# A change to a kernel

A Trainium2 kernel in raw Bass. Each change is traced through the code before it is run; then its result is given, and at the end why.

## The inputs

From the reference program:

~~~python
D_MODEL = 1024
BATCH = 1
SEQ = 512
DEPTH = 2
HEAD_DIM = 64
A_HEADS = 8
A_WIDTH = A_HEADS * HEAD_DIM
DILATED_PATTERNS = ((128, 1), (512, 4), (2048, 16))
DIL_BLOCK = 128
DIFF_HEADS = 4
DIFF_QK_WIDTH = 2 * DIFF_HEADS * HEAD_DIM
DIFF_V_DIM = 2 * HEAD_DIM
DIFF_V_WIDTH = DIFF_HEADS * DIFF_V_DIM
Q_BLOCK = 128
ATT_IN_WIDTH = 3 * A_WIDTH + 2 * DIFF_QK_WIDTH + DIFF_V_WIDTH
ATT_MIX_WIDTH = A_WIDTH + DIFF_V_WIDTH
ROPE_THETA = 10000.0
HGRN_EXPAND = 128
HGRN_HEADS = D_MODEL // HGRN_EXPAND
HGRN_KEY_DIM = HGRN_EXPAND
HGRN_VAL_DIM = D_MODEL // HGRN_HEADS
HGRN_FORGET_WIDTH = HGRN_HEADS * HGRN_KEY_DIM
HGRN_VAL_WIDTH = HGRN_HEADS * HGRN_VAL_DIM
REC_IN_WIDTH = 2 * HGRN_FORGET_WIDTH + 2 * HGRN_VAL_WIDTH
REC_MIX_WIDTH = HGRN_VAL_WIDTH
HGRN_CHUNK = 64
FFN_HIDDEN = (8 * D_MODEL + 3 * 256 - 1) // (3 * 256) * 256
N_ATT_LAYERS = (DEPTH + 1) // 2
N_REC_LAYERS = DEPTH // 2
NORM_EPS = 1e-6
NEG_INF = -1e30
_drawn_inputs = setup_inputs
def setup_inputs(seed: int = 0) -> dict:
    key = jax.random.key(seed)
    ks = jax.random.split(key, 12)
    def dense(k, shape, fan_in):
        return jax.random.normal(k, shape, jnp.float32) * fan_in ** -0.5
    x = jax.random.normal(ks[0], (BATCH, SEQ, D_MODEL), jnp.float32)
    norm_gains = 1.0 + 0.05 * jax.random.normal(ks[1], (DEPTH, 4, D_MODEL), jnp.float32)
    att_w_in = dense(ks[2], (N_ATT_LAYERS, D_MODEL, ATT_IN_WIDTH), D_MODEL)
    att_lambda = 0.1 * jax.random.normal(ks[3], (N_ATT_LAYERS, 4, HEAD_DIM), jnp.float32)
    att_subln = 1.0 + 0.05 * jax.random.normal(ks[4], (N_ATT_LAYERS, DIFF_V_DIM), jnp.float32)
    att_w_out = dense(ks[5], (N_ATT_LAYERS, ATT_MIX_WIDTH, D_MODEL), ATT_MIX_WIDTH)
    rec_w_in = dense(ks[6], (N_REC_LAYERS, D_MODEL, REC_IN_WIDTH), D_MODEL)
    rec_lower_bounds = 0.5 * jax.random.normal(ks[7], (N_REC_LAYERS, HGRN_FORGET_WIDTH), jnp.float32)
    rec_gnorm = 1.0 + 0.05 * jax.random.normal(ks[8], (N_REC_LAYERS, HGRN_VAL_DIM), jnp.float32)
    rec_w_out = dense(ks[9], (N_REC_LAYERS, REC_MIX_WIDTH, D_MODEL), REC_MIX_WIDTH)
    ffn_w_in = dense(ks[10], (DEPTH, D_MODEL, 2 * FFN_HIDDEN), D_MODEL)
    ffn_w_out = dense(ks[11], (DEPTH, FFN_HIDDEN, D_MODEL), FFN_HIDDEN)
    return {'x': x, 'norm_gains': norm_gains, 'att_w_in': att_w_in, 'att_lambda': att_lambda,
            'att_subln': att_subln, 'att_w_out': att_w_out, 'rec_w_in': rec_w_in,
            'rec_lower_bounds': rec_lower_bounds, 'rec_gnorm': rec_gnorm, 'rec_w_out': rec_w_out,
            'ffn_w_in': ffn_w_in, 'ffn_w_out': ffn_w_out}
def setup_inputs(seed=0):
    import zlib
    import numpy as np
    out = dict(_drawn_inputs(seed))
    spreads = {}
    factors = {'att_lambda': 6.858}
    for name, (base, spread) in spreads.items():
        noise = np.random.default_rng([zlib.crc32(name.encode()), seed]).standard_normal(out[name].shape)
        drawn = base * np.exp(spread * noise) if base else spread * noise
        out[name] = jnp.asarray(drawn.astype(out[name].dtype))
    for name, factor in factors.items():
        out[name] = (out[name] * factor).astype(out[name].dtype)
    return out
~~~

## The kernel

This version passes the check below. Parts that the changes do not touch are left out, as marked.

~~~python
from contextlib import ExitStack
import numpy as np
import concourse.bass as bass
from concourse import mybir
P = 128
F32 = mybir.dt.float32
F32R = mybir.dt.float32r
U8 = mybir.dt.uint8
ALU = mybir.AluOpType
ACT = mybir.ActivationFunctionType
AXX = mybir.AxisListType.X
D = 1024
T = 512
KT = D // P
TT = T // P
HD = 64
SCALE = HD ** -0.5
# ... lines 18 to 27 left out
ATT_IN = 0
ATT_OUT = ATT_IN + 12
FFN_IN = (ATT_OUT + 4, ATT_OUT + 4 + 22 + 12 + 16 + 4)
FFN_OUT = (FFN_IN[0] + 22, FFN_IN[1] + 22)
REC_IN = FFN_OUT[0] + 12
# ... lines 33 to 35 left out
class Steps:
    def __init__(self, sem, names):
        self.sem, self.names, self.k = sem, names, 0
        self.at = {n: k + 1 for k, n in enumerate(names)}
        assert len(self.at) == len(names)
    def wait(self, eng, name, i=0):
        eng.wait_ge(self.sem, i * len(self.names) + self.at[name])
# ... lines 43 to 46 left out
def trunk(nc, x, norm_gains, att_w_in, att_lambda, att_subln, att_w_out, rec_w_in,
          rec_lower_bounds, rec_gnorm, rec_w_out, ffn_w_in, ffn_w_out,
          cos_t, sin_t, mask_a, mask_b, ident_in, level_masks, out):
    with ExitStack() as ctx:
        def sb(name, shape, dt=F32):
            return ctx.enter_context(nc.sbuf_tensor(name, shape, dt))
        def sem(name):
            return ctx.enter_context(nc.semaphore(name))
        def phase(*items):
            with ExitStack() as e:
                return [e.enter_context(nc.sbuf_tensor(n, s, d)) for n, s, d in items]
        bank = [ctx.enter_context(nc.psum_tensor(f"bank{i}", [P, T], F32)) for i in range(8)]
        xres = sb("xres", [P, KT, T])
        act_hi = sb("act_hi", [P, KT, T], F32R)
        (act_lo,) = phase(("act_lo", [P, KT, T], F32R))
        mix_ffn = sb("mix_ffn", [P, KT, T])
# ... lines 63 to 66 left out
        ones = sb("ones", [P, P])
# ... lines 68 to 71 left out
        rB = sb("rB", [P, T])
        rM = sb("rM", [P, T])
        rT = sb("rT", [P, TT])
        ln_tmp = sb("ln_tmp", [P, T])
        lnT_tmp = sb("lnT_tmp", [P, TT])
        sq_ring = sb("sq_ring", [P, 2, T])
        xsq = sb("xsq", [P, T])
        (msq,) = (sb("msq", [P, T]),)
        (rope, vtok, qk_st, mskA, mskB, cosr, sinr, rtmp, prob, probT, rsum, nmax, rinv, oss,
         lam_s) = phase(
             ("rope", [P, 4, 2, 2, T], F32), ("vtok", [P, TT, D], F32),
             ("qk_st", [P, 2, 2, T], F32), ("mskA", [P, T], F32), ("mskB", [P, T], F32),
             ("cosr", [P, T], F32), ("sinr", [P, T], F32), ("rtmp", [P, 4, T], F32),
             ("prob", [P, 8, T], F32), ("probT", [P, 2, T], F32),
             ("rsum", [P, 4, 4], F32), ("nmax", [P, 4, 4], F32), ("rinv", [P, 4, 4], F32),
             ("oss", [P, 3, TT], F32), ("lam_s", [P, 8], F32))
# ... lines 88 to 93 stand in the diff
        (mix_att,) = phase(("mix_att", [P, KT, T], F32))
        hid_hi, hid_lo, f_g, f_u = phase(
            ("hid_hi", [P, FT, T], F32R), ("hid_lo", [P, FT, T], F32R),
            ("f_g", [P, 2, T], F32), ("f_u", [P, T], F32))
        (y_out,) = phase(("y_out", [P, TT, D], F32))
        (rv, rmask, rzero, lb, ro, b_sb, e_sb, m_sb, qb_sb, ke_sb, keT, att, state, r_sq,
         r_rs, ebl, q_sb, k_sb) = phase(
             ("rv", [P, TT, D], F32), ("rmask", [P, NL, P], U8),
             ("rzero", [P, 2 * T], F32), ("lb", [P, 5, 8], F32), ("ro", [P, TT, D], F32),
             ("b_sb", [P, 2, T], F32), ("e_sb", [P, 2, 2, T], F32),
             ("m_sb", [P, 4, 2, T], F32), ("qb_sb", [P, 2, T], F32), ("ke_sb", [P, 2, T], F32),
             ("keT", [P, 2, 3, P], F32), ("att", [P, 2, T], F32), ("state", [P, 2, 3, P], F32),
             ("r_sq", [P, T], F32), ("r_rs", [P, 3, 8, TT], F32), ("ebl", [P, 2, TT], F32),
             ("q_sb", [P, 2, T], F32), ("k_sb", [P, 2, T], F32))
        (mix_rec,) = phase(("mix_rec", [P, KT, T], F32))
        gate, og = phase(
            ("_rv", [P, TT, D], F32), ("_rm", [P, NL, P], U8), ("_rz", [P, 2 * T], F32),
            ("_lb", [P, 5, 8], F32), ("_ro", [P, TT, D], F32), ("gate", [P, 2, TT, UC], F32),
# ... lines 112 to 120 left out
        setup = sem("setup")
        colsT, colsR = sem("colsT"), sem("colsR")
        lam_v, lam_a, lam_t = sem("lam_v"), sem("lam_a"), sem("lam_t")
# ... lines 124 to 132 stand in the diff
        qk_evac = sem("qk_evac")
        qk_in = [sem("qk_in0"), sem("qk_in1")]
        qd_in = [sem("qd_in0"), sem("qd_in1")]
# ... lines 136 to 144 left out
        rv_evac = sem("rv_evac")
# ... lines 146 to 170 left out
        def split_hi(act, pair, slot, halves=False, part=None):
            if isinstance(pair, int) and pair * 2 + slot >= UNITS:
                return
            if not (isinstance(pair, int) and pair == 0):
                act.wait_ge(unit_done, pair * 2 + (slot - 1))
            act.wait_ge(raw_in[slot], pair * 16 + 16)
            a = nc.scalar.activation(of_unit(whi, slot, halves, part), of_unit(raw, slot, halves, part), ACT.Copy)
            if part != 0:
                a.then_inc(w_hi, 1)
        def split_lo(dve, pair, slot, halves=False, part=None):
            if isinstance(pair, int) and pair * 2 + slot >= UNITS:
                return
            dve.wait_ge(w_hi, pair * 2 + slot + 1)
            v = nc.vector.tensor_tensor(of_unit(wlo, slot, halves, part), of_unit(raw, slot, halves, part),
                                        fview(of_unit(whi, slot, halves, part)), ALU.subtract)
            if part != 0:
                v.then_inc(w_lo, 1)
        def unit_features(pe, pair, slot, nk, hi, lo, banks, k0=0, first=True, last=True,
                          rope_cols=False, ready=None, free=None, w0=0, part=False):
            pe.wait_ge(w_lo, pair * 2 + slot + 1)
            if free is not None:
                pe.wait_ge(*free)
            for k in range(nk):
                if ready is not None:
                    pe.wait_ge(ready[0], ready[1] + k0 + k + 1)
                for m in range(2):
# ... lines 197 to 200 left out
                    o = bank[banks + m][:, :]
                    nc.tensor.matmul(o, pick(whi), hi[:, k0 + k, :], start=first and k == 0, stop=False)
                    nc.tensor.matmul(o, pick(whi), lo[:, k0 + k, :], start=False, stop=False)
                    mm = nc.tensor.matmul(o, pick(wlo), hi[:, k0 + k, :], start=False,
                                          stop=last and k == nk - 1)
            if not part:
                mm.then_inc(unit_done, 1)
        def unit_tokens(pe, pair, slot, banks, ready=None, free=None, ks=range(KT)):
            pe.wait_ge(w_lo, pair * 2 + slot + 1)
            if free is not None:
                pe.wait_ge(*free)
            for k in ks:
                if ready is not None:
                    pe.wait_ge(ready[0], ready[1] + k + 1)
                for t in range(TT):
                    o = bank[banks + t // 2][:, (t % 2) * UC:(t % 2 + 1) * UC]
# ... lines 217 to 221 left out
                    mm = nc.tensor.matmul(o, a_hi, wlo[:, slot, k, :], start=False,
                                          stop=k == KT - 1, skip_group_check=True)
            if ks[-1] == KT - 1:
                mm.then_inc(unit_done, 1)
        def gain(row, c):
            return cols[:, C_GAIN + row * KT + c:C_GAIN + row * KT + c + 1]
# ... lines 228 to 254 stand in the diff
            nc.scalar.activation(ln_tmp[:, :], bank[4][:, :], ACT.Ln, scale=1.0 / D, bias=eps_col[:, :])
            nc.scalar.activation(lnT_tmp[:, :], bank[5][:, 0:TT], ACT.Ln, scale=1.0 / D,
                                 bias=eps_col[:, :]).then_inc(stat_ln, 1)
            act.wait_ge(stat_ln, b + 1)
            nc.scalar.activation(rB[:, :], ln_tmp[:, :], ACT.Exp, scale=-0.5)
            nc.scalar.activation(rT[:, :], lnT_tmp[:, :], ACT.Exp, scale=-0.5).then_inc(r_ready, 1)
        def mixer_evac_act(act, b, mix, unit, tile, banks):
            act.wait_ge(unit_done, unit + 1)
# ... lines 263 to 271 stand in the diff
            nc.vector.memset(msq[:, :], 0.0).then_inc(m_acc, 1)
        def mixer_sum_dve(dve, b, tile):
            for m in range(2):
# ... lines 275 to 304 stand in the diff
            for t in range(TT):
                sp.dma_start(x_in[:, t, :], x[0, t * P:(t + 1) * P, :]).then_inc(x_in_sem[t], 16)
# ... lines 307 to 313 left out
            def att_load(u):
# ... lines 315 to 317 left out
                else:
                    load(sp, u // 2, u % 2, weight_rows(att_w_out[0], 0, KT, (u - ATT_OUT) * UC))
# ... lines 320 to 365 left out
            for layer in range(2):
# ... lines 367 to 375 left out
                if layer == 0:
# ... lines 377 to 380 left out
                    sp.wait_ge(m_mm, 2)
# ... lines 382 to 433 left out
        ROPE_AT = {u: n for n, u in enumerate(ROPE_UNITS)}
        V_UNITS = (4, 5, 8, 11)
# ... lines 436 to 443 left out
        def copied(eng, m):
            if m >= A_ITEMS:
                eng.wait_ge(pT_act, 24 + m - A_ITEMS + 1)
            elif m % 4 == 3:
                eng.wait_ge(pT_dve, m // 4 + 1)
            else:
                eng.wait_ge(pT_act, 3 * (m // 4) + m % 4 + 1)
        @block.tensor
        def _(pe):
            mm = nc.tensor.matmul
# ... lines 454 to 457 left out
            for c in range(KT):
                if c >= 4:
                    pe.wait_ge(x_new, c - 3)
# ... lines 461 to 467 left out
            mm(bank[6][:, 0:1], ones[0:1, :], lam_s[0:1, 4:5], start=True, stop=True).then_inc(lam_t, 1)
            for u in range(4):
                unit_features(pe, u // 2, u % 2, KT, act_hi, act_lo, 2 * (u % 2), rope_cols=True,
                              ready=(x_lo, 0) if u == 0 else None,
                              free=(x_new, 8) if u < 2 else (qk_evac, u - 1))
# ... lines 473 to 538 left out
            def output_part(u, k):
                unit_features(pe, ATT_OUT // 2, u, 1, act_hi, act_lo, (6, 0)[u], ready=(oa_lo, 0), k0=k, w0=k,
                              first=k == 0, last=k == 7, part=k < 7, free=((oa_lo, 4), (neg_done, 64))[u] if k == 0 else None)
# ... lines 542 to 548 left out
            for m in range(ITEMS):
                unit, ks = unit_of_step(m)
                half = 0
                def projections(ks):
                    for k in ks:
                        free = None
                        if k == 0:
                            before = unit - 1
                            free = (qk_evac, ROPE_AT[before] + 1) if before in ROPE_AT else (v_evac, V_UNITS.index(before) + 1)
                        if unit in ROPE_AT:
                            unit_features(pe, unit // 2, unit % 2, 1, act_hi, act_lo, 6, k0=k, w0=k, first=k == 0,
                                          last=k == KT - 1, rope_cols=True, free=free, part=k < KT - 1)
                        else:
                            unit_tokens(pe, unit // 2, unit % 2, 6, free=free, ks=(k,))
# ... lines 563 to 584 left out
                output_part(1, k)
            def out_projection(base, ready, b):
                for u in range(2 if base == ATT_OUT else 0, 4):
# ... lines 588 to 594 stand in the diff
                fv = fvs[layer]
                def pair(i):
                    peeled = isinstance(i, int)
                    for s in range(2):
                        unit_features(pe, i + FFN_IN[layer] // 2, s, KT, act_hi, act_lo, 2 * s,
                                      ready=(x_lo, KT * b) if peeled and s == 0 else None,
                                      free=None if peeled else (fv.sem, i * len(fv.names) - (len(fv.names) - fv.at["g1" if s == 0 else "u1"])))
# ... lines 602 to 606 left out
                with pe.Fori(0, 2) as i:
                    for v in range(6):
                        m, kc = divmod(v, 3)
                        nk = min(8, FT - 8 * kc)
# ... lines 611 to 619 stand in the diff
                post_pe(pe, b + 1)
            out_projection(ATT_OUT, (oa_lo, 0), 1)
            ffn(0)
# ... lines 623 to 629 stand in the diff
                for s in range(2):
                    unit_features(pe, j + (REC_IN // 2 + 2), s, KT, act_hi, act_lo, 2 * s,
                                  free=(rv_evac, 3 + s) if isinstance(j, int) else (s_qf, j * 2))
            def heads(j):
                ev.wait(pe, "qgate", j)
                for a in range(2):
                    for c in range(TT):
                        cs = slice(c * P, (c + 1) * P)
                        last = mm(bank[6 + a][:, cs], k_sb[:, a, cs], q_sb[:, a, cs], start=True, stop=True)
                    ht.done(last, f"diag{a}")
                for l in range(NL):
# ... lines 641 to 646 left out
                    for a in range(2):
# ... lines 648 to 651 left out
                        for c in range(TT):
                            m = m_sb[:, l % 4, a, c * P:(c + 1) * P]
                            last = mm(bank[6 + a][:, c * P:(c + 1) * P], m, m, start=True, stop=True)
                        ht.done(last, f"lev{l}_{a}")
                for a in range(2):
                    hk.wait(pe, f"keT{a}", j)
                    for c in range(3):
                        last = mm(bank[4 + a][:, c * P:(c + 1) * P], keT[:, a, c, :],
                                  rv[:, c, bass.ds(j * UC + a * P, P)], start=True, stop=True)
                    ht.done(last, f"u{a}")
                for a in range(2):
# ... lines 663 to 665 left out
                    for c in range(TT):
                        cs = slice(c * P, (c + 1) * P)
                        last = mm(bank[6 + a][:, cs], att[:, a, cs], rv[:, c, bass.ds(j * UC + a * P, P)],
                                  start=True, stop=c == 0)
                        if c:
                            last = mm(bank[6 + a][:, cs], qb_sb[:, a, cs], state[:, a, c - 1, :],
# ... lines 672 to 674 left out
            def gates(u, free):
                unit_tokens(pe, REC_IN // 2 + 6 + u // 2, u % 2, 2 * (u % 2), free=free)
# ... lines 677 to 692 left out
            gates(3, (g_silu, 8))
            for u in range(4):
                gated_transposes(u)
# ... lines 696 to 702 stand in the diff
                last.then_inc(yT_done, 1)
        @block.gpsimd
        def _(pool):
            g = nc.gpsimd
# ... lines 707 to 723 stand in the diff
                    v = lambda ap: ap.rearrange("p a t -> p (a t)")
                    ep.done(g.tensor_tensor(v(e[:, :, :]), v(e[:, :, :]), v(src[:, :, :]), ALU.mult), x)
                for l, L in enumerate(LEVELS):
# ... lines 727 to 734 left out
                    ep.done(g.tensor_tensor(v(m_sb[:, l % 4]), v(e_sb[:, l % 2]), v(k_sb[:, :, :]), ALU.mult), f"mk{l}")
                scaled("qb", qb_sb, q_sb, "eb")
# ... lines 737 to 743 stand in the diff
            act.preload_act_table_set(EXP_LN)
            act.dma_start(ident[:, :], ident_in).then_inc(ident_in_sem, 16)
# ... lines 746 to 755 left out
            A(cols[:, :], bank[7][:, 0:C_ALL], ACT.Copy).then_inc(colsR, 1)
            act.wait_ge(colsR, 1)
            for c in range(KT):
                tile_act(act, 0, c)
                if c == 1:
                    split_hi(act, 0, 0, True)
            act.wait_ge(lam_v, 2)
            A(lam_s[0:1, 2:4], lam_s[0:1, 0:2], ACT.Exp).then_inc(lam_a, 1)
            def evac_qk(u, banks):
# ... lines 765 to 768 left out
                for h in range(2):
                    last = A(rtmp[:, h, :], bank[banks + h][:, :], ACT.Copy)
                last.then_inc(qk_evac, 1)
            split_hi(act, 0, 1, True)
            stat_act(act, 0)
            for u in range(4):
                split_hi(act, (u + 2) // 2, u % 2, u + 2 in ROPE_AT)
                evac_qk(u, 2 * (u % 2))
            def tokens_evac(u, unit, dst, base, count, stat, banks, tiles=range(TT)):
                act.wait_ge(r_ready, stat + 1)
                act.wait_ge(unit_done, unit + 1)
                for t in tiles:
                    last = A(dst[:, t, base:base + UC], bank[banks + 2 * (u % 2) + t // 2][:, (t % 2) * UC:(t % 2 + 1) * UC],
                             ACT.Copy, scale=rT[:, t:t + 1])
                last.then_inc(count, 1)
            def exponential(n):
                _, _, i, row = score(n)
                act.wait_ge(neg_done, n + 1)
                A(prob[:, n % 8, 0:(i + 1) * P], prob[:, n % 8, 0:(i + 1) * P], ACT.Exp, scale=-1.0,
                  bias=nmax[:, row, i:i + 1], accum_out=rsum[:, row, i:i + 1]).then_inc(p_done, 1)
            def copy_pT(m):
# ... lines 790 to 793 left out
                A(probT[:, m % 2, 0:N], bank[3][:, 0:N], ACT.Copy).then_inc(pT_act, 1)
            def output_hi(c):
                act.wait_ge(oT_done, c + 1)
                A(act_hi[:, c, :], bank[OUT_BANK[c]][:, :], ACT.Copy,
                  scale=1.0 if c < 4 else lam_s[:, 6:7]).then_inc(oa_hi, 1)
# ... lines 799 to 801 left out
            def norm_root(d):
                bn.wait(act, "ss_eps", d)
                bna.done(A(oss[:, 1, :], oss[:, 0, :], ACT.Ln, scale=1.0 / P), "ln")
                bna.wait(act, "ln", d)
                bna.done(A(oss[:, 2, :], oss[:, 1, :], ACT.Exp, scale=-0.5), "r")
            tokens_evac(0, 4, vtok, 0, v_evac, 0, 4)
            split_hi(act, 3, 0, True)
# ... lines 809 to 811 left out
            for m in range(ITEMS):
# ... lines 813 to 821 left out
                if split_of_step(m, 0):
                    u, half = split_of_step(m, 0)
                    split_hi(act, u // 2, u % 2, u in ROPE_AT, half)
# ... lines 825 to 835 left out
            def out_projection(base, b, mix):
                for u in range(4):
                    if u == 2 or u == 0 and base != ATT_OUT:
                        split_hi(act, base // 2 + u // 2, 1)
                    banks = (6, 0, 2, 4)[u] if base == ATT_OUT else 2 * (u % 2)
                    mixer_evac_act(act, b, mix, base + u, 2 * u, banks)
                    if u % 2 == 0:
                        split_hi(act, base // 2 + u // 2 + 1, 0)
                post_act(act, b)
            def ffn(layer):
                b = 1 + 2 * layer
# ... lines 847 to 855 stand in the diff
                    split_hi(act, i + (base + 1), 0)
                    for m in range(2):
                        fv.wait(act, f"h{m}", i)
                        fa.done(A(hid_hi[:, bass.ds(i * 2 + m, 1), :].rearrange("p a t -> p (a t)"),
                                  f_g[:, m, :], ACT.Copy), f"hi{m}")
# ... lines 861 to 864 left out
                base = FFN_OUT[layer] // 2
                def six_units(i):
                    for v in range(6):
                        m, kc = divmod(v, 3)
                        if v % 2 == 0:
                            split_hi(act, i * 3 + (base + v // 2), 1)
                        if kc == 2:
                            mixer_evac_act(act, b + 1, mix_ffn, i * 6 + (FFN_OUT[layer] + v), i * 4 + 2 * m, 2 * m)
                        if v % 2 == 0:
                            split_hi(act, i * 3 + (base + v // 2 + 1), 0)
# ... lines 875 to 880 left out
                post_act(act, b + 1)
            out_projection(ATT_OUT, 1, mix_att)
# ... lines 883 to 889 stand in the diff
                    act.wait_ge(lb_v, 1)
                    A(lb[:, 1, :], lb[:, 0, :], ACT.Exp).then_inc(lb_a, 1)
                tokens_evac(u, REC_IN + u, rv, u * UC, rv_evac, 2, 0)
                if u % 2 == 0:
                    split_hi(act, pair + 1, 0)
            flat = lambda ap: ap.rearrange("p a t -> p (a t)")
            blocks = lambda ap, L: flat(ap).rearrange("p (b h t) -> p b h t", h=2, t=L)
            def level_exps(j, ls):
                for l in ls:
                    ev.wait(act, f"d{l}", j)
                    for x, h, sgn in (("et", 1, 1.0), ("es", 0, -1.0)):
                        v = blocks(e_sb[:, l % 2], LEVELS[l])[:, :, h, :]
                        ea.done(A(v, v, ACT.Exp, scale=sgn), f"{x}{l}")
            def gates_and_decays(j):
                def exp_ln(x, src, e, count):
                    v = flat(e_sb[:, e])
                    act.wait_ge(s_qf, j * 2 + count)
                    ea.done(A(v, flat(src[:, :, :]), ACT.Exp, scale=-1.0), f"{x}e")
                    ea.wait(act, f"{x}e", j)
                    ea.done(A(v, v, ACT.Ln, bias=one_col[:, :]), f"{x}l")
                    ea.wait(act, f"{x}l", j)
                exp_ln("f", k_sb, 1, 1)
                ea.done(A(flat(e_sb[:, 1]), flat(e_sb[:, 1]), ACT.Exp, scale=-1.0), "fs")
                exp_ln("q", q_sb, 0, 2)
                ev.wait(act, "key", j)
                ea.done(A(flat(e_sb[:, 1]), flat(e_sb[:, 1]), ACT.Ln), "g")
                ea.done(A(flat(e_sb[:, 0]), flat(e_sb[:, 0]), ACT.Exp, scale=-1.0), "qs")
# ... lines 917 to 920 left out
                ea.done(A(flat(ke_sb[:, :, :]), flat(ke_sb[:, :, :]), ACT.Exp, scale=-1.0), "eke")
                level_exps(j, range(4))
            def heads(j, splits):
                level_exps(j, range(4, NL))
                for a in range(2):
                    ht.wait(act, f"keT{a}", j)
                    hk.done(A(keT[:, a, :, :].rearrange("p c t -> p (c t)"), bank[4 + a][:, 0:3 * P], ACT.Copy), f"keT{a}")
                for slot in range(2):
                    split_hi(act, splits, slot)
                for a in range(2):
                    ht.wait(act, f"o{a}", j)
                    v = bank[6 + a][:, :].rearrange("p (c t) -> p c t", c=TT)
                    hk.done(A(ro[:, :, bass.ds(j * UC + a * P, P)], v, ACT.Copy), f"ocopy{a}")
# ... lines 934 to 949 left out
            A(r_rs[:, 1, :, :], r_rs[:, 0, :, :], ACT.Ln, scale=1.0 / P, bias=eps_col[:, :]).then_inc(rrs_a, 1)
            act.wait_ge(rrs_a, 1)
            A(r_rs[:, 2, :, :], r_rs[:, 1, :, :], ACT.Exp, scale=-0.5).then_inc(rrs_a, 1)
            def gate_silu(u):
                act.wait_ge(unit_done, REC_IN + 12 + u + 1)
                if u >= 2:
                    act.wait_ge(g_mul, 8 * (u - 1))
                for t in range(TT):
                    A(gate[:, u % 2, t, :], bank[2 * (u % 2) + t // 2][:, (t % 2) * UC:(t % 2 + 1) * UC],
                      ACT.Silu, scale=rT[:, t:t + 1]).then_inc(g_silu, 1)
# ... lines 960 to 964 left out
            for c in range(KT):
                act.wait_ge(gT_done, c + 1)
                A(act_hi[:, c, :], bank[4 + c % 2][:, :], ACT.Copy, scale=cols[:, C_GN:C_GN + 1]).then_inc(gT_hi, 1)
# ... lines 968 to 970 left out
            for c in range(KT):
                act.wait_ge(yT_done, c + 1)
                b = (0, 1, 2, 3, 5, 6, 7, 4)[c]
                A(y_out[:, :, c * P:(c + 1) * P], bank[b][:, :].rearrange("p (a f) -> p a f", a=TT), ACT.Copy).then_inc(y_copied, 1)
        @block.vector
        def _(dve):
# ... lines 977 to 987 left out
            V.tensor_reduce(lam_s[0:1, 0:2], lam_in[0:1, :, :].rearrange("p (a b) d -> p a b d", b=2)[:, :, 0, :],
                            axis=AXX, op=ALU.add).then_inc(lam_v, 1)
            for c in range(KT + 1):
                if c < KT:
                    dve.wait_ge(xT_done, c + 1)
                    V.tensor_copy(xres[:, c, :], bank[c % 4][:, :]).then_inc(x_new, 1)
# ... lines 994 to 998 left out
            STT(out=lam_s[0:1, 4:5], in0=lam_s[0:1, 2:3], scalar=LAMBDA_INIT, in1=lam_s[0:1, 3:4],
                op0=ALU.add, op1=ALU.subtract).then_inc(lam_v, 1)
# ... lines 1001 to 1005 left out
            dve.wait_ge(r_ready, 1)
# ... lines 1007 to 1010 left out
            def rotate(u, step):
# ... lines 1012 to 1017 left out
                dst = rtmp[:, 2:4, :] if step == 0 else rtmp[:, 0:2, :]
                TTo(dst, rtmp[:, 0:2, :], tab, ALU.mult).then_inc(rope_mul, 1)
# ... lines 1020 to 1023 left out
            def negated(n):
# ... lines 1025 to 1030 left out
                V.tensor_tensor_reduce(out=prob[:, n % 8, 0:N], in0=bank[n % 3][:, 0:N], in1=msk[:, T - N:T],
                                       scale=-SCALE, scalar=3e38, op0=ALU.add, op1=ALU.min,
# ... lines 1033 to 1079 left out
            split_lo(dve, 3, 0, True)
            for n in range(3):
                negated(n)
            for m in range(ITEMS):
# ... lines 1084 to 1096 left out
                if split_of_step(m, 2):
                    u, half = split_of_step(m, 2)
                    split_lo(dve, u // 2, u % 2, u in ROPE_AT, half)
# ... lines 1100 to 1111 left out
            def out_projection(base, b, mix):
                mixer_zero_dve(dve, b)
                for u in range(4):
                    if u % 2 == 0:
                        if u == 2 or base != ATT_OUT:
                            split_lo(dve, base // 2 + u // 2, 1)
                        split_lo(dve, base // 2 + u // 2 + 1, 0)
                    mixer_sum_dve(dve, b, 2 * u)
                post_dve(dve, b, mix)
            def ffn(layer):
                b = 1 + 2 * layer
# ... lines 1123 to 1131 stand in the diff
                            fv.wait(dve, f"lo{m}", i - 1)
                        fv.done(TTo(f_g[:, m, :], bank[m][:, :], rB[:, :], ALU.mult), f"g{m}")
                    split_lo(dve, i + (base + 1), 0)
                    dve.wait_ge(unit_done, i * 2 + (FFN_IN[layer] + 2))
# ... lines 1136 to 1144 left out
                    for m in range(2):
                        fa.wait(dve, f"hi{m}", i)
                        dst, hi = (t[:, bass.ds(i * 2 + m, 1), :].rearrange("p a t -> p (a t)") for t in (hid_lo, hid_hi))
                        fv.done(TTo(dst, f_g[:, m, :], fview(hi), ALU.subtract), f"lo{m}")
# ... lines 1149 to 1152 left out
                base = FFN_OUT[layer] // 2
                def six_units(i):
                    for v in range(6):
                        m, kc = divmod(v, 3)
                        if v % 2 == 0:
                            split_lo(dve, i * 3 + (base + v // 2), 1)
                        if kc == 2:
                            mixer_sum_dve(dve, b + 1, i * 4 + 2 * m)
                        if v % 2 == 0:
                            split_lo(dve, i * 3 + (base + v // 2 + 1), 0)
# ... lines 1163 to 1167 left out
                    six_units(1)
                post_dve(dve, b + 1, mix_ffn)
            out_projection(ATT_OUT, 1, mix_att)
# ... lines 1171 to 1177 stand in the diff
            TTo(lb[:, 1, :], lb[:, 1, :], lb[:, 2, :], ALU.mult).then_inc(lb_v, 1)
            dve.wait_ge(lb_v, 3)
            TTo(lb[:, 3, :], lb[:, 1, :], lb[:, 1, :], ALU.subtract).then_inc(lb_v, 1)
            dve.wait_ge(lb_v, 4)
            TS(lb[:, 4, :], lb[:, 3, :], -1.0, 1.0, ALU.mult, ALU.add).then_inc(lb_v, 1)
            split_lo(dve, REC_IN // 2 + 1, 0)
            split_lo(dve, REC_IN // 2 + 1, 1)
            split_lo(dve, REC_IN // 2 + 2, 0)
# ... lines 1186 to 1188 left out
            def qf_evac(j, s):
                dve.wait_ge(unit_done, j * 2 + (REC_IN + 4 + s + 1))
# ... lines 1191 to 1193 left out
            def diff(j, l):
# ... lines 1195 to 1201 left out
                ev.done(TTo(flat(e_sb[:, l % 2]).rearrange("p (b t) -> p b t", t=2 * L), v,
                            v[:, :, L - 1:L].to_broadcast([P, 2 * T // (2 * L), 2 * L]), ALU.subtract), f"d{l}")
# ... lines 1204 to 1209 left out
            def gates_and_decays(j):
                ea.wait(dve, "fs", j)
                for a in range(2):
                    col = lambda r: lb[:, r, bass.ds(j * 2 + a, 1)]
                    last = TS(e_sb[:, 1, a, :], e_sb[:, 1, a, :], col(4), col(3), ALU.mult, ALU.add)
                ev.done(last, "forget")
                ev.wait(dve, "forget", j)
                ev.done(TS(flat(k_sb[:, :, :]), flat(e_sb[:, 1]), -1.0, 1.0, ALU.mult, ALU.add), "key")
                ea.wait(dve, "g", j)
                dve.wait_ge(setup, 3)
                ev.done(V.tensor_tensor_scan(flat(b_sb[:, :, :]), rzero[:, :], flat(e_sb[:, 1]), 0.0,
                                             ALU.mult, ALU.add), "scan")
# ... lines 1222 to 1248 left out
            def heads(j, then, split):
# ... lines 1250 to 1268 left out
                for a in range(2):
                    ht.wait(dve, f"u{a}", j)
                    for c in range(1, 4):
# ... lines 1272 to 1274 left out
                        else:
                            ho.wait(dve, f"s{c - 1}_{a}", j)
                            ho.done(STT(out=state[:, a, c - 1, :], in0=state[:, a, c - 2, :],
                                        scalar=ebl[:, a, c - 1:c], in1=u, op0=ALU.mult, op1=ALU.add), f"s{c}_{a}")
                if then is not None:
                    qf_evac(then, 0)
                split_lo(dve, split, 0)
                for a in range(2):
                    hk.wait(dve, f"osq{a}", j)
# ... lines 1284 to 1289 stand in the diff
            split_lo(dve, qf + 1, 0)
            qf_evac(0, 1)
            qf_evac(0, 0)
            with dve.Fori(1, 4) as j:
                split_lo(dve, j + qf, 1)
                gates_and_decays(j - 1)
                heads(j - 1, j, j + (qf + 1))
            split_lo(dve, qf + 4, 1)
            gates_and_decays(3)
            heads(3, None, qf + 5)
            split_lo(dve, qf + 5, 1)
# ... lines 1301 to 1317 left out
            split_lo(dve, qf + 6, 0)
# ... lines 1319 to 1324 left out
            out_projection(REC_OUT, 3, mix_rec)
            ffn(1)
def constants():
    half = HD // 2
    inv = (10000.0 ** (-np.arange(0, HD, 2, dtype=np.float32) / HD)).astype(np.float32)
    ang = np.arange(T, dtype=np.float32)[None, :] * inv[:, None]
    cos, sin = (np.tile(f(ang).astype(np.float32), (P // half, 1)) for f in (np.cos, np.sin))
    rel = (T - P) + np.arange(P)[:, None] - np.arange(T)[None, :]
# ... lines 1333 to 1354 left out
~~~

## The check

Each version is built for the chip and then run in the instruction-level simulator with its race detector on. The run must end, and the outputs must be finite and agree with the reference within bounds. A version can fail by a data race, a semaphore race, a deadlock, NaN or inf, wrong values, a read of memory that it has not written, or a refusal by the build. The simulator fills memory that was never written with NaN and refuses most reads of bytes that still belong to an earlier tile.

## Change 1, to the kernel above

~~~diff
--- before.py
+++ after.py
@@ -88,6 +88,7 @@
         x_in, _skip, lam_in, colsrc = phase(
             ("x_in", [P, TT, D], F32), ("_skip", [P, TT, D], F32), ("lam_in", [P, 4, HD], F32),
             ("colsrc", [P, P], F32))
+        _skip, sqs = phase(("_first", [P, KT, T], F32), ("sqs", [P, KT, T], F32))
         by_block = lambda ap: ap.rearrange("p (i d) -> p i d", i=TT)
         oA = [by_block(ap) for ap in (sq_ring[:, 0, :], sq_ring[:, 1, :], xsq[:, :], msq[:, :])]
         osq, oB = ln_tmp, (by_block(rM[:, :]), by_block(rB[:, :]))
@@ -124,9 +125,12 @@
         xT_done = sem("xT_done")
         x_new = sem("x_new")
         x_hi, x_lo = sem("x_hi"), sem("x_lo")
-        x_sq, x_acc = sem("x_sq"), sem("x_acc")
+        x_sq = sem("x_sq")
+        x_sumA, x_sumB = sem("x_sumA"), sem("x_sumB")
+        x_odd = sem("x_odd")
         stat_mm, stat_ln, r_ready = sem("stat_mm"), sem("stat_ln"), sem("r_ready")
         m_evac, m_acc = sem("m_evac"), sem("m_acc")
+        m_copy = sem("m_copy")
         m_mm, m_ln, rM_ready, m_scaled = sem("m_mm"), sem("m_ln"), sem("rM_ready"), sem("m_scaled")
         rope_tab, rope_mul, rope_out, v_evac = (
             sem("rope_tab"), sem("rope_mul"), sem("rope_out"), sem("v_evac"))
@@ -228,27 +232,27 @@
         def tile_act(act, b, c):
             act.wait_ge(x_new, KT * b + c + 1)
             nc.scalar.activation(act_hi[:, c, :], xres[:, c, :], ACT.Copy, scale=gain(2 * b, c)).then_inc(x_hi, 1)
-            if c >= 3:
-                act.wait_ge(x_acc, 7 * b + c - 2)
-            dst = xsq[:, :] if c == 0 else sq_ring[:, c % 2, :]
-            nc.scalar.activation(dst, xres[:, c, :], ACT.Square).then_inc(x_sq, 1)
+            nc.scalar.activation(sqs[:, c, :], xres[:, c, :], ACT.Square).then_inc(x_sq, 1)
         def tile_lo(dve, b, c):
             dve.wait_ge(x_hi, KT * b + c + 1)
             nc.vector.scalar_tensor_tensor(out=act_lo[:, c, :], in0=xres[:, c, :], scalar=gain(2 * b, c),
                                            in1=fview(act_hi[:, c, :]), op0=ALU.mult,
                                            op1=ALU.subtract).then_inc(x_lo, 1)
-        def squares_pool(pool, b):
-            for c in range(1, KT):
-                pool.wait_ge(x_sq, KT * b + c + 1)
-                if c > 1:
-                    pool.wait_ge(x_acc, 7 * b + c - 1)
-                nc.gpsimd.tensor_tensor(xsq[:, :], xsq[:, :], sq_ring[:, c % 2, :], ALU.add).then_inc(x_acc, 1)
+        def squares_sum(eng, engine, b, first, done):
+            for c in range(first + 1, first + 4):
+                eng.wait_ge(x_sq, KT * b + c + 1)
+                if c > first + 1:
+                    eng.wait_ge(done, 3 * b + c - first - 1)
+                engine.tensor_tensor(sqs[:, first, :], sqs[:, first, :], sqs[:, c, :], ALU.add).then_inc(done, 1)
         def stat_pe(pe, b):
-            pe.wait_ge(x_acc, 7 * (b + 1))
-            nc.tensor.matmul(bank[4][:, :], ones[:, :], xsq[:, :], start=True, stop=True)
+            pe.wait_ge(x_sumA, 3 * (b + 1))
+            pe.wait_ge(x_sumB, 3 * (b + 1))
+            for c in (0, 4):
+                nc.tensor.matmul(bank[4][:, :], ones[:, :], sqs[:, c, :], start=c == 0, stop=c == 4)
             for t in range(TT):
-                mm = nc.tensor.matmul(bank[5][:, t:t + 1], xsq[:, t * P:(t + 1) * P], ones[:, 0:1],
-                                      start=True, stop=True)
+                for c in (0, 4):
+                    mm = nc.tensor.matmul(bank[5][:, t:t + 1], sqs[:, c, t * P:(t + 1) * P], ones[:, 0:1],
+                                          start=c == 0, stop=c == 4)
             mm.then_inc(stat_mm, 1)
         def stat_act(act, b):
             act.wait_ge(stat_mm, b + 1)
@@ -263,9 +267,10 @@
             for m in range(2):
                 if not (isinstance(tile, int) and tile == 0):
                     act.wait_ge(m_acc, tile + (9 * (b - 1) + m))
+                nc.scalar.activation(sq_ring[:, m, :], bank[banks + m][:, :], ACT.Square).then_inc(m_evac, 1)
+            for m in range(2):
                 nc.scalar.activation(mix[:, bass.ds(tile + m, 1), :].rearrange("p a t -> p (a t)"),
-                                     bank[banks + m][:, :], ACT.Copy)
-                nc.scalar.activation(sq_ring[:, m, :], bank[banks + m][:, :], ACT.Square).then_inc(m_evac, 1)
+                                     bank[banks + m][:, :], ACT.Copy).then_inc(m_copy, 1)
         def mixer_zero_dve(dve, b):
             if b > 1:
                 dve.wait_ge(m_mm, b - 1)
@@ -275,30 +280,46 @@
                 dve.wait_ge(m_evac, tile + (KT * (b - 1) + m + 1))
                 dve.wait_ge(m_acc, tile + (9 * (b - 1) + m + 1))
                 nc.vector.tensor_tensor(msq[:, :], msq[:, :], sq_ring[:, m, :], ALU.add).then_inc(m_acc, 1)
+        def sum_bank(b):
+            return bank[6 if b == 1 else 4][:, :]
         def post_pe(pe, b):
             pe.wait_ge(m_acc, 9 * b)
-            nc.tensor.matmul(bank[4][:, :], ones[:, :], msq[:, :], start=True, stop=True).then_inc(m_mm, 1)
+            nc.tensor.matmul(sum_bank(b), ones[:, :], msq[:, :], start=True, stop=True).then_inc(m_mm, 1)
+        NEXT = {1: FFN_IN[0], 2: REC_IN, 3: FFN_IN[1]}
         def post_act(act, b):
+            if b < 4:
+                split_hi(act, NEXT[b] // 2, 1)
             act.wait_ge(m_mm, b)
-            nc.scalar.activation(ln_tmp[:, :], bank[4][:, :], ACT.Ln, scale=1.0 / D,
+            nc.scalar.activation(ln_tmp[:, :], sum_bank(b), ACT.Ln, scale=1.0 / D,
                                  bias=eps_col[:, :]).then_inc(m_ln, 1)
             act.wait_ge(m_ln, b)
             nc.scalar.activation(rM[:, :], ln_tmp[:, :], ACT.Exp, scale=-0.5).then_inc(rM_ready, 1)
             if b < 4:
                 for c in range(KT):
                     tile_act(act, b, c)
+        def post_add(eng, engine, b, mix, c, done):
+            eng.wait_ge(m_scaled, KT * (b - 1) + c + 1)
+            engine.tensor_tensor(xres[:, c, :], xres[:, c, :], mix[:, c, :], ALU.add).then_inc(done, 1)
         def post_dve(dve, b, mix):
+            if b < 4:
+                split_lo(dve, NEXT[b] // 2, 1)
             dve.wait_ge(rM_ready, b)
+            dve.wait_ge(m_copy, KT * b)
             for c in range(KT + 2):
                 if c < KT:
                     nc.vector.scalar_tensor_tensor(out=mix[:, c, :], in0=mix[:, c, :], scalar=gain(2 * b - 1, c),
                                                    in1=rM[:, :], op0=ALU.mult, op1=ALU.mult).then_inc(m_scaled, 1)
-                if 1 <= c <= KT:
-                    dve.wait_ge(m_scaled, KT * (b - 1) + c)
-                    nc.vector.tensor_tensor(xres[:, c - 1, :], xres[:, c - 1, :], mix[:, c - 1, :],
-                                            ALU.add).then_inc(x_new, 1)
+                    if c == 0 or b == 4 and c % 2 == 0:
+                        post_add(dve, nc.vector, b, mix, c, x_new)
                 if c >= 2 and b < 4:
                     tile_lo(dve, b, c - 2)
+            if b < 4:
+                squares_sum(dve, nc.vector, b, 0, x_sumA)
+        def post_pool(pool, b, mix):
+            for c in range(1, KT, 2 if b == 4 else 1):
+                post_add(pool, nc.gpsimd, b, mix, c, x_odd if b == 4 else x_new)
+            if b < 4:
+                squares_sum(pool, nc.gpsimd, b, 4, x_sumB)
         block = ctx.enter_context(nc.Block())
         @block.sync
         def _(sp):
@@ -588,7 +609,7 @@
                     unit_features(pe, base // 2 + u // 2, u % 2, KT, act_hi, act_lo,
                                   2 * (u % 2) + (2 if base == ATT_OUT else 0),
                                   ready=ready if u == 0 else None,
-                                  free=(m_evac, KT * (b - 1) + 2 * (u - 1)) if u >= 2 and base != ATT_OUT else None)
+                                  free=(m_copy, KT * (b - 1) + 2 * (u - 1)) if u >= 2 and base != ATT_OUT else None)
                 post_pe(pe, b)
             def ffn(layer):
                 b = 1 + 2 * layer
@@ -611,9 +632,9 @@
                         if kc == 0:
                             fv.wait(pe, "u1", FFN // UC - 1)
                             if m == 0:
-                                pe.wait_ge(m_evac, i * 4 + KT * b - 2) if b else None
+                                pe.wait_ge(m_copy, i * 4 + KT * b - 2)
                             else:
-                                pe.wait_ge(m_evac, i * 4 + KT * b)
+                                pe.wait_ge(m_copy, i * 4 + KT * b)
                         fv.wait(pe, "lo1", (8 * kc + nk) // 2 - 1)
                         unit_features(pe, i * 3 + (FFN_OUT[layer] // 2 + v // 2), v % 2, nk, hid_hi, hid_lo,
                                       2 * m, k0=8 * kc, first=kc == 0, last=kc == 2)
@@ -623,7 +644,7 @@
             for u in range(4):
                 unit_tokens(pe, REC_IN // 2 + u // 2, u % 2, 2 * (u % 2),
                             ready=(x_lo, 2 * KT) if u == 0 else None,
-                            free=(rv_evac, u - 1) if u >= 2 else (m_evac, 2 * KT))
+                            free=(rv_evac, u - 1) if u >= 2 else (m_copy, 2 * KT))
                 if u == 0:
                     stat_pe(pe, 2)
             def qf_pair(j):
@@ -696,7 +717,10 @@
             out_projection(REC_OUT, (gT_lo, 0), 3)
             ffn(1)
             for c in range(KT):
-                pe.wait_ge(x_new, 4 * KT + c + 1)
+                if c % 2:
+                    pe.wait_ge(x_odd, c // 2 + 1)
+                else:
+                    pe.wait_ge(x_new, 4 * KT + c // 2 + 1)
                 b = (0, 1, 2, 3, 5, 6, 7, 4)[c]
                 for t in range(TT):
                     last = tr(bank[b][:, t * P:(t + 1) * P], xres[:, c, t * P:(t + 1) * P], ident[:, :])
@@ -707,17 +731,18 @@
             g.memset(ones[:, :], 1.0)
             g.memset(eps_col[:, :], EPS)
             g.memset(one_col[:, :], 1.0).then_inc(setup, 1)
-            squares_pool(pool, 0)
+            squares_sum(pool, g, 0, 0, x_sumA)
+            squares_sum(pool, g, 0, 4, x_sumB)
             for n, (p, s) in enumerate(ROPE_UNITS.values()):
                 pool.wait_ge(rope_mul, 2 * (n + 1))
                 g.tensor_tensor(rope[:, p, s, 0, :], rtmp[:, 0, :], rtmp[:, 3, :], ALU.subtract).then_inc(rope_out, 1)
                 g.tensor_tensor(rope[:, p, s, 1, :], rtmp[:, 1, :], rtmp[:, 2, :], ALU.add).then_inc(rope_out, 1)
-            squares_pool(pool, 1)
-            pool.wait_ge(m_mm, 2)
+            post_pool(pool, 1, mix_att)
+            post_pool(pool, 2, mix_ffn)
+            pool.wait_ge(r_ready, 3)
             g.memset(rzero[:, :], 1.0).then_inc(setup, 1)
             pool.wait_ge(setup, 2)
             g.memset(rzero[:, :].rearrange("p (c t) -> p c t", t=CH)[:, :, 0:1], 0.0).then_inc(setup, 1)
-            squares_pool(pool, 2)
             def level_keys(j):
                 def scaled(x, e, src, decay):
                     ea.wait(pool, decay, j)
@@ -737,7 +762,8 @@
             level_keys(0)
             with pool.Fori(1, 4) as j:
                 level_keys(j)
-            squares_pool(pool, 3)
+            post_pool(pool, 3, mix_rec)
+            post_pool(pool, 4, mix_ffn)
         @block.scalar
         def _(act):
             A = nc.scalar.activation
@@ -847,9 +873,10 @@
                 fv, fa = fvs[layer], fas[layer]
                 base = FFN_IN[layer] // 2
                 def pair(i):
-                    split_hi(act, i + base, 1)
                     if isinstance(i, int):
                         stat_act(act, b)
+                    else:
+                        split_hi(act, i + base, 1)
                     for m in range(2):
                         fv.wait(act, f"g{m}", i)
                         fa.done(A(f_g[:, m, :], f_g[:, m, :], ACT.Silu), f"s{m}")
@@ -883,7 +910,7 @@
             ffn(0)
             for u in range(4):
                 pair = REC_IN // 2 + u // 2
-                if u % 2 == 0:
+                if u == 2:
                     split_hi(act, pair, 1)
                 if u == 0:
                     stat_act(act, 2)
@@ -1123,9 +1150,10 @@
                 fv, fa = fvs[layer], fas[layer]
                 base = FFN_IN[layer] // 2
                 def pair(i):
-                    split_lo(dve, i + base, 1)
                     if isinstance(i, int):
                         dve.wait_ge(r_ready, b + 1)
+                    else:
+                        split_lo(dve, i + base, 1)
                     dve.wait_ge(unit_done, i * 2 + (FFN_IN[layer] + 1))
                     for m in range(2):
                         if not isinstance(i, int):
@@ -1171,7 +1199,6 @@
             ffn(0)
             lbc = cols[:, C_LB:C_LB + 8]
             TTo(lb[:, 0, :], lbc, lbc, ALU.subtract).then_inc(lb_v, 1)
-            split_lo(dve, REC_IN // 2, 1)
             dve.wait_ge(lb_a, 1)
             V.reciprocal(lb[:, 2, :], lb[:, 1, :]).then_inc(lb_v, 1)
             dve.wait_ge(lb_v, 2)
@@ -1284,6 +1311,7 @@
                     ho.done(V.tensor_reduce(r_rs[:, 0, bass.ds(j * 2 + a, 1), :].rearrange("p a c -> p (a c)"),
                                             r_sq[:, :].rearrange("p (c v) -> p c v", c=TT), axis=AXX, op=ALU.add), f"ss{a}")
             dve.wait_ge(rmask_in, 16)
+            dve.wait_ge(r_ready, 3)
             V.tensor_copy(rmask[:, :, :], flat(qb_sb[:, :, :])[:, 0:NL * P].rearrange("p (l t) -> p l t", l=NL)).then_inc(rmask_ready, 1)
             dve.wait_ge(rmask_ready, 1)
             split_lo(dve, qf, 1)
~~~

### Trace

1. Hunks in order.
 - `sqs` [P,KT,T] added behind a 16 KiB placeholder in a phase.
 - `x_acc` becomes `x_sumA`/`x_sumB`; `x_odd` and `m_copy` are added.
 - Squares go to `sqs`; two chains of three adds; the statistic matmuls take two terms in banks 4 and 5.
 - Mixer evacuation does Square first, then Copy with `m_copy`.
 - `sum_bank` is 6 for b=1, else 4. `split_hi`/`split_lo` of the next slot 1 move into post.
 - Residual adds move mostly to Pool; squares go half to DVE.
 - PE waits change from `m_evac` to `m_copy`; the final transposes wait `x_new`/`x_odd`.
 - Pool's sequence is rearranged; `rzero` and `rmask` wait `r_ready` 3.
 - Peeled pairs and the recurrent start lose one split each.

2. Where does `sqs` lie? One c-slice is 2048 B, so `sqs` is bytes 16384 to 32768 of the phase region. At b=0 `x_in` occupies 0 to 16384, `_skip` the next 16 KiB, and `lam_in` starts at 32768: disjoint. `rope` is 32 KiB, and its p=2,3 overlap `sqs`. Pool writes rope after `rope_mul`, which DVE issues after `dve.wait_ge(r_ready, 1)`; that follows `stat_mm` 1, hence both PE reads of `sqs`. At b=1, `tile_act` follows `act.wait_ge(m_mm, b)`, and PE waited earlier in its queue for the DMAs that read rope (`qk_in`, `qd_in`).

3. FFN overlap: `hid_hi` is FT=22 slices, 45056 B from 0, covering `mix_att` and `sqs`. ACT's first `hid_hi` write follows `stat_act`, which waits `stat_mm` 2; PE got there through `x_sumA` 6 and `x_sumB` 6, so all reads of `sqs` are done. Pool's last read of `mix_att` increments `x_new` to 16, awaited by `tile_act` c=7. At b=2 `m_mm` 2 covers PE's `hid_hi` reads before squares land there.

4. Recurrent overlap, the tight one. `rv` 0 to 16384, `rmask` NL*128 B (NL is unprinted; seven would be 896), `rzero` 4096 B, then `lb` 160 B. `lb` starts near 4992 within `sqs`, inside slice c=2 (4096 to 6144); this holds for any NL up to 14. `TTo(lb[:, 0, :], ...)` follows `post_dve(2)` with no `r_ready` wait. Could a square or a sum still touch slice 2? ACT wrote it before `x_sq` 19, which DVE waited. Its only reader is DVE's c=2 add, and the c=3 add waited `x_sumA` 3*2+2=8. Slice 2 is dead by then; PE reads slices 0 and 4, Pool 4 to 7. `rzero` covers slices 0 to 2 and waits `r_ready` 3, after PE's statistic. `rmask` covers slice 0 and waits the same. `ro` overlaps later slices, but its writes follow the scan, which waits `setup` 3, itself after `r_ready` 3. At b=3 `ro` has been consumed before the gated transposes, ahead of `m_mm` 3.

5. `act_lo` is a released phase and `mix_ffn` is allocated directly after it: same bytes. At b=2 DVE writes `act_lo[c-2]` while Pool adds `mix_ffn`. For slice 1: Pool add, `x_new` 18, ACT hi, `x_hi` 18, then `tile_lo`. Slice 7 goes the same way at 24. The DVE scaling of a slice precedes its add by `m_scaled`. The aliasing is ordered.

6. Two engines increment `x_new`. For b=1, DVE's c=0 add gives 9; Pool's first add waits `m_scaled` 2, from the scaling issued after that DVE add. VectorE is strict FIFO and, as the skill's "VectorE: DVE Perf Modes" describes, the held next operation starts after the pipe empties; so 9 is DVE's and 10 to 16 are Pool's in order. DVE's 17 comes after `tile_lo` 7 saw Pool's 16. For b=4 nothing orders DVE's evens after Pool's odds, and they have separate semaphores: `x_new` 33..36, `x_odd` 1..4. PE waits 33,1,34,2,...,36,4: counts match. `x_sumA` is Pool's at b=0 (1..3), DVE's at b=1 (4..6), separated by `r_ready` 1.

7. Sums by hand. b=1, first=0: c=1 waits `x_sq` 10; c=2 waits 11 and `x_sumA` 4; c=3 waits 12 and 5; ends at 6. first=4: `x_sq` 14..16, `x_sumB` 4,5, ends 6. b=3 ends at 12, PE's wait. The b=0 calls run one after the other on Pool.

8. PSUM groups: bank 5 column t has start at slice 0 and accumulate at slice 4 before the next column starts. A later start clears bits across the bank, not data, by the skill's "PSUM — Partial Sum Buffer", and each column is already complete. Bank 4 is one group of two.

9. Bank conflicts: b=1 units use banks 6, 0, 2, 4. `post_pe(1)` needs `m_acc` 9, so `m_evac` 8, while u=3 copies of banks 4 and 5 may still run. The sum goes to bank 6, copied in unit 0 long before on FIFO ACT. `stat_pe(1)` touches 4 and 5 after squares queued behind those copies. For b=2..4 evacuations use banks 0 to 3 and the sum 4. FFN, layer 0, i=1, m=0 waits `m_copy` 10 and m=1 waits 12, exactly the earlier copies; layer 1 gives 26 and 28. REC_OUT u=2 waits 18, u=3 waits 20. The first REC units wait 16. Final transposes follow DVE's `m_copy` 32. `sq_ring[m]` at tile 2 waits `m_acc` 2 or 3 above the base, the sums of the old tiles.

10. Copies and scaling: `mix` is now written after `m_evac`, so does DVE scale too early? `dve.wait_ge(m_copy, KT * b)` answers that before the first scaling.

11. Moved splits: NEXT pairs are 8, 25 and 35. `split_hi(8, 1)` waits `unit_done` 16, unit 15 having finished without it; slot 0 of pair 8 was split just before. The others need 50 and 70. `post_dve` waits only on that split. Peeled pairs and the u=0 recurrent split are dropped once each, so `w_hi`/`w_lo` counts stand. The SP load lines are mostly unprinted; the printed `sp.wait_ge(m_mm, 2)` depends on PE and earlier sums.

12. Deadlock in post: DVE `tile_lo(c-2)` needs Pool's add c-2, which needs scaling c-2, already issued. Pool's `r_ready` 3 wait needs ACT and PE, which need only sums Pool completed. Pool's `xres` writes at b=2 follow its own `x_sq` 16 wait and DVE's later `m_scaled`. Operands are SBUF F32, legal on Pool.

13. Weighing: no uncovered access appears. The riskiest is the `lb` write into live `sqs` territory, closed by the c=3 add's wait on `x_sumA`; next is shared `x_new`, resting on DVE order. Residual doubt lies in unprinted lines and the detector's view of mixed increments. The forecast is a pass.

Verdict before the run: it passes the check (chance of passing: 84 in 100).

### Result

The version passed the check.

## Why change 1 passed

A near version failed with a data race:

~~~text
PsumBankConflict: PSUM bank conflict (core 0): PE WRITE(bank4) and the earlier Activation READ(bank4) both use PSUM bank 4, partitions 0-31, and nothing orders them: the earlier instruction is Activation instruction #227 and engine PE is only synchronized with Activation instructions through #226.
Prior Instruction I-5664 : ACT Activation out=[dt.float32@mix_att_set+3072:[[4096, 128], [1, 512]]] in=[dt.float32@bank4_set:[[512, 128], [1, 512]], 0, 1, 0] func=ActivationFunctionType.Copy  update:S[m_copy]++1
[cut]
~~~

From that version to this one:

~~~diff
--- before.py
+++ after.py
@@ -281,7 +281,9 @@
                 dve.wait_ge(m_acc, tile + (9 * (b - 1) + m + 1))
                 nc.vector.tensor_tensor(msq[:, :], msq[:, :], sq_ring[:, m, :], ALU.add).then_inc(m_acc, 1)
+        def sum_bank(b):
+            return bank[6 if b == 1 else 4][:, :]
         def post_pe(pe, b):
             pe.wait_ge(m_acc, 9 * b)
-            nc.tensor.matmul(bank[4][:, :], ones[:, :], msq[:, :], start=True, stop=True).then_inc(m_mm, 1)
+            nc.tensor.matmul(sum_bank(b), ones[:, :], msq[:, :], start=True, stop=True).then_inc(m_mm, 1)
         NEXT = {1: FFN_IN[0], 2: REC_IN, 3: FFN_IN[1]}
         def post_act(act, b):
@@ -289,5 +291,5 @@
                 split_hi(act, NEXT[b] // 2, 1)
             act.wait_ge(m_mm, b)
-            nc.scalar.activation(ln_tmp[:, :], bank[4][:, :], ACT.Ln, scale=1.0 / D,
+            nc.scalar.activation(ln_tmp[:, :], sum_bank(b), ACT.Ln, scale=1.0 / D,
                                  bias=eps_col[:, :]).then_inc(m_ln, 1)
             act.wait_ge(m_ln, b)
~~~

The change makes `mixer_evac_act` issue both Squares, then both Copies, so `m_evac` no longer covers the Copies. `pe.wait_ge(m_acc, 9 * b)` reaches back only to the Squares. For b=1 the last unit sits in banks 4 and 5, by `(6, 0, 2, 4)[u]`.

In the near version, `post_pe` wrote bank 4. The message names an Activation Copy reading bank 4 into `mix_att_set+3072`, which is slice 6 (6*512), with `m_copy`. It is Activation #227, while PE was ordered only through #226, by position likely the Square of m=1.

Here `sum_bank(1)` is bank 6. Its Copy belongs to unit 0 and precedes the later Squares on the FIFO ScalarE queue, so `m_acc` 9 covers it. `stat_pe(1)` does use banks 4 and 5, but waits for the sums of squares that ACT issues after those Copies. For b=2 to 4 the evacuations use banks 0 to 3, so bank 4 is free. In the passing kernel the Copy came before the Square, so `m_evac` covered both.

The rule is in the message and in the skill's PSUM page: two engines on one bank and quadrant need an order.

`dve.wait_ge(m_copy, KT * b)` states the order between the Copies and the scaling of `mix`. The line before it, `dve.wait_ge(rM_ready, b)`, already waits for an Exp that ACT issues after those Copies on its FIFO queue, so the printed code does not show that the scaling needs the second wait; its removal is not run.

On a chip. No chip run of this version is shown, and a pass in the simulator leaves that open.

The trace in hindsight. The forecast was right, and step 9 decided it.
- Step 6: "the held next operation" is false. Under the skill's held rule these operands all start in quadrant 0, so nothing printed there holds it; FIFO order remains.
- Step 11: "`post_dve` waits only on that split" is false. It also waits `rM_ready`, `m_copy` and, in `tile_lo` and `post_add`, `x_hi` and `m_scaled`.
- Step 12: "need only sums Pool completed" is false. `stat_pe(2)` also waits `x_sumA` 9, which DVE raises, and PE first runs unit 0 behind `x_lo`. No cycle follows.

The pass settles, for the simulator, the mixed `x_new` increments and the aliasing. Step 11 left the SP loads unseen.

To carry over. When a bank's reads are reordered so that the awaited semaphore fires before the last read, check every later PE write of that bank, the statistic matmul included, against the new last read.
